# A change to a kernel

A Trainium2 kernel in raw Bass. Each change is traced through the code before it is run; then its result is given, and at the end why.

## The inputs

From the reference program:

~~~python
D_MODEL = 1024
BATCH = 1
SEQ = 1024
DEPTH = 1
CTX_LEN = 256
GRID_W = 64
D_MIX = D_MODEL
RET_HEADS = 4
RET_DK = 64
RET_DV = 128
D_RET_QK = RET_HEADS * RET_DK
D_RET_V = RET_HEADS * RET_DV
FOURIER_GROUPS = 4
FOURIER_CH = 128
D_FOURIER = FOURIER_GROUPS * FOURIER_CH
D_IN = 2 * D_RET_QK + 3 * D_RET_V + D_FOURIER
D_FF = 2816
RET_CHUNK = 128
ROPE_BASE = 10000.0
N_MOD = 9
EPS = 1e-6
kernel_name = "hybrid_retention_fourier_macaron_dit_block"
_drawn_inputs = setup_inputs
def setup_inputs(seed: int = 0) -> dict:
    key = jax.random.key(seed)
    ks = jax.random.split(key, 18)
    f32 = jnp.float32
    nrm = lambda k, shape, s: (jax.random.normal(k, shape, f32) * s)
    gain = lambda k, shape: 1.0 + 0.02 * jax.random.normal(k, shape, f32)
    base_decay = jnp.log(1.0 - 2.0 ** (-5.0 - jnp.arange(RET_HEADS, dtype=f32)))
    ret_log_decay = base_decay[None, None, :] * (1.0 + 0.05 * jax.random.normal(ks[11], (DEPTH, 2, RET_HEADS), f32))
    return {
        "x": nrm(ks[0], (BATCH, SEQ, D_MODEL), 1.0),
        "c": nrm(ks[1], (BATCH, D_MODEL), 1.0),
        "ctx": nrm(ks[2], (BATCH, CTX_LEN, D_MODEL), 1.0),
        "c_ctx": nrm(ks[3], (D_MODEL,), 1.0),
        "w_mod": nrm(ks[4], (DEPTH, D_MODEL, N_MOD * D_MODEL), 0.5 * D_MODEL ** -0.5),
        "b_mod": nrm(ks[5], (DEPTH, N_MOD * D_MODEL), 0.02),
        "norm_ffn1": gain(ks[6], (DEPTH, D_MODEL)),
        "w13_ffn1": nrm(ks[7], (DEPTH, D_MODEL, 2 * D_FF), D_MODEL ** -0.5),
        "w2_ffn1": nrm(ks[8], (DEPTH, D_FF, D_MODEL), D_FF ** -0.5),
        "norm_mix": gain(ks[9], (DEPTH, D_MODEL)),
        "w_in": nrm(ks[10], (DEPTH, D_MODEL, D_IN), D_MODEL ** -0.5),
        "ret_log_decay": ret_log_decay,
        "w_out": nrm(ks[12], (DEPTH, D_MIX, D_MODEL), D_MIX ** -0.5),
        "norm_ffn2": gain(ks[13], (DEPTH, D_MODEL)),
        "w13_ffn2": nrm(ks[14], (DEPTH, D_MODEL, 2 * D_FF), D_MODEL ** -0.5),
        "w2_ffn2": nrm(ks[15], (DEPTH, D_FF, D_MODEL), D_FF ** -0.5),
        "norm_final": gain(ks[16], (D_MODEL,)),
    }
def setup_inputs(seed=0):
    import zlib
    import numpy as np
    out = dict(_drawn_inputs(seed))
    spreads = {}
    factors = {'norm_ffn1': 8.0, 'norm_mix': 32.967, 'norm_ffn2': 22.326, 'norm_final': 8.366}
    for name, (base, spread) in spreads.items():
        noise = np.random.default_rng([zlib.crc32(name.encode()), seed]).standard_normal(out[name].shape)
        drawn = base * np.exp(spread * noise) if base else spread * noise
        out[name] = __import__('jax').numpy.asarray(drawn.astype(out[name].dtype))
    for name, factor in factors.items():
        out[name] = (out[name] * factor).astype(out[name].dtype)
    return out
~~~

## The kernel

This version passes the check below. Parts that the changes do not touch are left out, as marked.

~~~python
from contextlib import ExitStack
import numpy as np
import concourse.bass as bass
from concourse import mybir
from concourse.alu_op_type import AluOpType as ALU
F32 = mybir.dt.float32
F32R = mybir.dt.float32r
ACT = mybir.ActivationFunctionType
P = 128
D = 1024
KT = D // P
SEQ, CTX = 1024, 256
# ... lines 13 to 17 left out
H, DK, DV = 4, 64, 128
FG, FC = 4, 128
CH = 128
NCH, NCC = SEQ // CH, CTX // CH
# ... lines 22 to 24 left out
HALF = 512
NQ = SEQ // 4
UP_UNITS = 6
U_FFN1 = 0
U_MIX = U_FFN1 + UP_UNITS * GROUPS
MIX_GROUPS = (("fu", 4), ("kc", 0), ("vc", 1), ("qk", 0), ("v", 1), ("gf", 2), ("gb", 3))
U_DFT = U_MIX + 4 * len(MIX_GROUPS)
# ... lines 32 to 38 stand in the diff
    def __init__(self, tag, u0, chunks, gate, with_mods):
        self.tag, self.u0, self.chunks, self.gate, self.with_mods = tag, u0, chunks, gate, with_mods
        self.C = len(chunks)
        self.spans = ((0, 3, 2), (3, NMOD - 2, 1), (NMOD - 2, GROUPS - 1, 0)) if with_mods else ((0, GROUPS - 1, 0),)
class Norm:
    def __init__(self, tag, chunks, shift, scale, gain):
        self.tag, self.chunks, self.shift, self.scale, self.gain = tag, chunks, shift, scale, gain
# ... lines 46 to 71 left out
def build(nc, t):
    ctx = ExitStack()
    with ctx:
        sem = lambda name: ctx.enter_context(nc.semaphore(name))
        slab = ctx.enter_context(nc.sbuf_tensor("slab", [P, 53000], F32))
        base = slab_offset(nc, slab)
        def place(name, words, offset, dtype=F32, shape=None):
            return nc.alloc_sbuf_tensor_at(name, [P, words] if shape is None else [P, *shape], dtype,
                                           offset=base + 4 * offset)
        o = 0
        h_lat = place("h_lat", 0, o, shape=[KT, SEQ]); o += KT * SEQ
        O_HCTX = o
# ... lines 84 to 90 left out
        O_R = o
# ... lines 92 to 99 left out
        def small(name, *shape):
            nonlocal o
            words = int(np.prod(shape))
            x = place(name, 0, o, shape=list(shape)); o += words + (-words) % 8
            return x
        mods = small("mods", NMOD, KT, 2)
        b_mod = small("b_mod", NMOD * KT)
        gains = small("gains", 4, KT)
        cond = small("cond", KT, 2)
        acol = small("acol", 3, KT, 2)
# ... lines 110 to 117 stand in the diff
        rs = small("rs", 2 * H)
        nmr = small("nmr", 2 * H)
        ones = small("ones", P)
        ident = small("ident", P)
        chan = small("chan", 2 * FC)
        O_ROPE = o
        rope = small("rope", NCH, 2, DK // 2)
        rtmp = small("rtmp", 2, 2 * H, DK // 2)
# ... lines 126 to 128 left out
        qk = place("qk", 0, O_R, shape=[NCH, HALF])
        ab_out = place("ab_out", 0, O_R, shape=[4, UNIT])
        kc = place("kc", 0, O_R + 4096, shape=[NCC, H * DK])
        v = place("v", 0, O_R + 4608, shape=[NCH + NCC, HALF])
        ut = place("ut", 0, O_R + 4608, shape=[FG, SEQ])
        gbuf_a = place("gbuf_a", 0, O_R + 9728, shape=[2, HALF])
        gbuf_b = place("gbuf_b", 0, O_HCTX, shape=[4, HALF])
        q = O_X
        ret_hi = place("ret_hi", 0, q, F32R, [H, SEQ]); q += H * SEQ
# ... lines 138 to 154 stand in the diff
        df_lo = place("df_lo", 0, q, F32R, [4, UNIT]); q += 4096
        z_hi = place("z_hi", 0, q, F32R, [4, 2, 2, FC]); q += 2048
        z_lo = place("z_lo", 0, q, F32R, [4, 2, 2, FC]); q += 2048
        assert q <= O_X + 2 * KT * TOK
        four_hi = place("four_hi", 0, O_R, F32R, [FG, SEQ])
        four_lo = place("four_lo", 0, O_R + 4096, F32R, [FG, SEQ])
        abuf = place("abuf", 0, O_R + 8192, shape=[4, 2, 2, FC])
        zf = place("zf", 0, O_HCTX, shape=[4, 2, 2, FC])
        ebuf = place("ebuf", 0, O_ROPE, shape=[2, 2, 2, FC])
        ps = ctx.enter_context(nc.psum_tensor("ps", [P, 8, HALF], F32))
        ab_dram = nc.dram_tensor("ab_dram", (NCH, P, UNIT), F32).ap()
        gate_dram = nc.dram_tensor("gate_dram", (NCH, P, 2, HALF), F32).ap()
        stage_in = [sem(f"stage_in{i}") for i in range(SLOTS)]
        hi_done, lo_done, mix_unit = sem("hi_done"), sem("lo_done"), sem("mix_unit")
        mod_in = [sem(f"mod_in{i}") for i in range(2)]
        mod_mm, mod_ready = sem("mod_mm"), sem("mod_ready")
        gate_ready = sem("gate_ready")
        mod_chain = sem("mod_chain")
        ctx_in, x_in, small_in, cond_ready, ones_set = (sem(n) for n in ("ctx_in", "x_in", "small_in", "cond_ready", "ones_set"))
        pre_in = [sem(f"pre_in{i}") for i in range(4)]
        rope_in = sem("rope_in")
        dve_step, act_prep = sem("dve_step"), sem("act_prep")
        FFN = [Ffn("1", U_FFN1, ALL, 0, True), Ffn("2", U_FFN2, LAT, 1, False)]
        for f in FFN:
            f.up_done, f.silu_done, f.mult_done, f.ghi_done, f.glo_done, f.down_done, f.acc_done = (
                sem(n + f.tag) for n in ("up_done", "silu_done", "mult_done", "ghi_done", "glo_done", "down_done", "acc_done"))
# ... lines 181 to 186 left out
        for tag, chunks, shift, scale, gain in (("a", ALL, 0, 1, 0), ("m", ALL, 3, 4, 1), ("b", LAT, 6, 7, 2), ("f", LAT, None, None, 3)):
# ... lines 188 to 190 left out
            n.total = [place(f"total{c}_{tag}", 0, at, shape=[chunks[c][1]]) for c, at in enumerate(sums)]
            n.scaled = [place(f"scaled{j}_{tag}", 0, at, shape=[HALF]) for j, at in enumerate(scaled)]
            n.sq, n.add, n.stat, n.var, n.root, n.rec, n.t, n.hi, n.lo = (
                sem(s + "_" + tag) for s in ("n_sq", "n_add", "n_stat", "n_var", "n_root", "n_rec", "n_t", "n_hi", "n_lo"))
            NORM[tag] = n
        mix_mm, mix_act, mix_dve = sem("mix_mm"), sem("mix_act"), sem("mix_dve")
        ab_spill = [sem(f"ab_spill{i}") for i in range(4)]
        gate_spill = [sem(f"gate_spill{i}") for i in range(6)]
# ... lines 199 to 206 stand in the diff
            sem(n) for n in ("ab_in", "z_done", "zhi_done", "zlo_done", "f_mm", "fhi_done", "flo_done"))
        out_mm, out_acc = sem("out_mm"), sem("out_acc")
        fin_done, stored = sem("fin_done"), sem("stored")
        block = ctx.enter_context(nc.Block())
# ... lines 211 to 213 left out
        outs = []
# ... lines 215 to 227 left out
        for n, (kind, i, banks, who) in enumerate(outs):
# ... lines 229 to 241 left out
        def _(sp):
            def unit(u, src, more=0):
                s = u % SLOTS
                sp.wait_ge(lo_done, more + (u - SLOTS + 1 + LO_BIAS))
                sp.dma_start(stage[:, s, :], src).then_inc(stage_in[s], 16)
# ... lines 247 to 253 stand in the diff
                sp.dma_start(h_lat[:, m:m + 2, :], t["x"][m:m + 2].rearrange("m p c -> p m c")).then_inc(x_in, 16)
            sp.dma_start(h_ctx[:, :, :], t["ctx"].rearrange("m p c -> p m c")).then_inc(ctx_in, 16)
            for n in range(4):
                sp.dma_start(mod_pre[:, 4 * n:4 * n + 4, :],
                             t["w_mod01"][4 * n:4 * n + 4].rearrange("n p c -> p n c")).then_inc(pre_in[n], 16)
            def mod_row(group, k):
                sp.wait_ge(mod_chain, KT * group + (k + 1))
# ... lines 261 to 284 left out
            for g, (name, cols) in enumerate(MIX_GROUPS):
                for u in range(4):
                    unit(U_MIX + 4 * g + u, t["w_in"][cols, u])
                if g == 0:
                    sp.wait_ge(NORM["m"].lo, KT * 3)
                    sp.dma_start(rope[:, :, :, :], t["rope"]).then_inc(rope_in, 16)
# ... lines 291 to 297 stand in the diff
                if i >= 2:
                    sp.wait_ge(y_done, i - 1)
                sp.dma_start(gin[:, i % 2, :, :], gate_dram[i]).then_inc(gate_in[i % 2], 16)
            unit(U_DFT + 3, t["dft"][3])
            for n in range(4):
                sp.wait_ge(ab_spill[n], 16 * 2)
            for g in range(FG):
                if g == 0:
                    sp.wait_ge(y_mm, NCH)
                    sp.wait_ge(ylo_done, NCH)
                else:
                    sp.wait_ge(z_done, g)
# ... lines 310 to 317 left out
            for c in range(2):
                for m in range(KT):
                    sp.wait_ge(fin_done, c * KT + m + 1)
                    sp.dma_start(t["out"][m, :, c * HALF:(c + 1) * HALF], h_lat[:, m, c * HALF:(c + 1) * HALF]).then_inc(stored, 16)
            sp.wait_ge(stored, 16 * 2 * KT)
        @block.tensor
        def _(pe):
            def sum_partitions(n, c):
                size = n.chunks[c][1]
                pe.wait_ge(n.add, n.added[c])
# ... lines 328 to 330 left out
            def mod_tile(w, col):
                for k in range(KT):
                    mm = pe.matmul(col, w[:, k * P:(k + 1) * P], cond[:, k, :], start=(k == 0), stop=(k == KT - 1))
                return mm
            def ffn(f, n, behind):
                C = f.C
                def down(i, c, m):
                    start, size, _ = f.chunks[c]
                    s4, s5 = (ring(f.u0 + u) % SLOTS for u in (4, 5))
                    step = c * KT + m
# ... lines 341 to 350 left out
                    for j, s in enumerate((s4, s5)):
                        mm = mm3(pe, ps[:, b, 0:size], w_hi[:, s, w], w_lo[:, s, w],
                                 g_hi[:, j, start:start + size], g_lo[:, j, start:start + size], j == 0, j == 1)
                    mm.then_inc(f.down_done, 1)
                def body(i, mod, last=False):
                    for u in range(4):
                        s = ring(f.u0 + u) % SLOTS
                        pe.wait_ge(lo_done, UP_UNITS * i + (f.u0 + u + 1 + LO_BIAS))
                        for c, (start, size, _) in enumerate(f.chunks):
# ... lines 360 to 366 left out
                            for k in range(KT):
# ... lines 368 to 370 left out
                                mm = mm3(pe, ps[:, b, 0:size], w_hi[:, s, w], w_lo[:, s, w],
                                         x_hi[:, k, start:start + size], x_lo[:, k, start:start + size], k == 0, k == KT - 1)
                            mm.then_inc(f.up_done, 1)
                    if mod:
                        pe.wait_ge(mod_chain, KT * i + (KT + 2))
                        pe.wait_ge(mod_ready, i + 2)
                        for n_ in range(KT):
                            for which in range(mod):
                                acc = mod_acc_ctx if which else mod_acc_lat
                                mm = pe.matmul(ps[:, 6, 2 * n_ + which:2 * n_ + which + 1], acc[:, n_ * P:(n_ + 1) * P],
# ... lines 381 to 398 left out
            for n in range(2 * KT):
                if n % 4 == 0:
                    pe.wait_ge(pre_in[n // 4], 16)
                mm = mod_tile(mod_pre[:, n, :], ps[:, 4 + n // KT, 2 * (n % KT):2 * (n % KT) + 2])
# ... lines 403 to 413 left out
            for g, (name, _) in enumerate(MIX_GROUPS):
                for u in range(4):
# ... lines 416 to 418 left out
                    for kk in range(2):
# ... lines 420 to 427 left out
                        for n in range(n_out):
# ... lines 429 to 431 left out
                            if name == "fu":
                                fg, c = n // 2, n % 2
                                w = slice(w0 + fg * FC, w0 + (fg + 1) * FC)
                                mm = mm3(pe, ps[:, n, :], w_hi[:, s, w], w_lo[:, s, w],
                                         x_hi[:, k, c * HALF:(c + 1) * HALF], x_lo[:, k, c * HALF:(c + 1) * HALF], k == 0, k == KT - 1)
                            else:
# ... lines 438 to 440 left out
                                mm = mm3(pe, ps[:, bank, 0:w.stop - w.start], x_hi[:, k, tok], x_lo[:, k, tok],
                                         w_hi[:, s, w], w_lo[:, s, w], k == 0, k == KT - 1)
                            if k == KT - 1:
                                mm.then_inc(mix_mm, 1)
                    if u < 3:
                        mm.then_inc(mix_unit, 1)
                if name == "vc":
# ... lines 448 to 450 left out
                    for n in range(NCH):
                        banks_free("ab", n)
                        for fg in range(FG):
                            mm = pe.matmul(ps[:, 4 + 2 * (n % 2) + fg // 2, (fg % 2) * 2 * FC:(fg % 2 + 1) * 2 * FC],
                                           ut[:, fg, n * P:(n + 1) * P], chan[:, :], start=True, stop=True)
# ... lines 456 to 488 stand in the diff
            for i in range(NCH):
                pe.wait_ge(t_act, i + 1)
# ... lines 491 to 516 stand in the diff
            for fg in range(FG):
                pe.wait_ge(zlo_done, fg + 1)
                for s in range(4):
# ... lines 520 to 523 left out
                    for ta in range(4):
                        w = z_hi[:, s, ta // 2, ta % 2, :], z_lo[:, s, ta // 2, ta % 2, :]
                        cols = slice(s * NQ, (s + 1) * NQ)
                        mm = mm3(pe, ps[:, b, 0:NQ], *w, df_hi[:, ta, cols], df_lo[:, ta, cols], ta == 0, ta == 3)
                    mm.then_inc(f_mm, 1)
            pe.wait_ge(flo_done, 4 * FG)
            for m in range(KT):
# ... lines 531 to 533 left out
                for c in range(2):
# ... lines 535 to 537 left out
                    cols = slice(c * HALF, (c + 1) * HALF)
                    for k in range(KT):
                        xh, xl = (ret_hi[:, k, cols], ret_lo[:, k, cols]) if k < H else (four_hi[:, k - H, cols], four_lo[:, k - H, cols])
                        w = slice(k * P, (k + 1) * P)
                        mm = mm3(pe, ps[:, n % 4, :], w_hi[:, s, w], w_lo[:, s, w], xh, xl, k == 0, k == KT - 1)
                    mm.then_inc(out_mm, 1)
# ... lines 544 to 547 left out
        def _(act):
# ... lines 549 to 553 left out
            def square(n, c, m):
                if m == 0:
                    dst = n.total[c][:, :]
                else:
# ... lines 558 to 560 left out
                    dst = n.square[r % 2][:, 0:n.chunks[c][1]]
# ... lines 562 to 609 left out
                with act.Fori(0, GROUPS - 1) as i:
                    body(i, False)
                body(GROUPS - 1, True)
# ... lines 613 to 619 stand in the diff
            n = NORM["a"]
            act.wait_ge(x_in, 16 * KT // 2)
            for c in range(2):
# ... lines 623 to 635 left out
            def copy_out(kind, i):
                mm, who, _, _ = order[kind, i]
                if who != "a":
                    return
                act.wait_ge(mix_mm, mm)
                if kind == "fu":
                    act.activation(ut[:, i // 2, (i % 2) * HALF:(i % 2 + 1) * HALF], ps[:, i, :], ACT.Copy).then_inc(mix_act, 1)
                elif kind == "kc":
                    act.activation(kc[:, i, :], ps[:, i, 0:H * DK], ACT.Copy, scale=DK ** -0.5).then_inc(mix_act, 1)
                elif kind == "vc":
                    act.activation(v[:, NCH + i, :], ps[:, 2 + i, :], ACT.Copy).then_inc(mix_act, 1)
# ... lines 647 to 653 left out
                elif kind == "qk":
# ... lines 655 to 658 left out
                    act.activation(qk[:, i, H * DK:HALF], ps[:, i, H * DK:HALF], ACT.Copy, scale=DK ** -0.5).then_inc(mix_act, 1)
                elif kind == "v":
                    act.activation(v[:, i, :], ps[:, i, :], ACT.Copy).then_inc(mix_act, 1)
                else:
                    n = i + (NCH if kind == "gb" else 0)
                    if n >= 6:
                        act.wait_ge(gate_spill[n % 6], 16 * (n // 6))
                    gb = gbuf_a[:, n % 6, :] if n % 6 < 2 else gbuf_b[:, n % 6 - 2, :]
                    act.activation(gb, ps[:, i, :], ACT.Silu).then_inc(mix_act, 1)
                    act.wait_ge(mix_act, order[kind, i][2])
                    act.dma_start(gate_dram[i, :, n // NCH, :], gb).then_inc(gate_spill[n % 6], 16)
            for g, (name, _) in enumerate(MIX_GROUPS):
# ... lines 671 to 678 left out
                if U + 3 < U_DFT:
                    act.wait_ge(mix_mm, order[name, n_out - 1][0])
                    hi(U + 3)
# ... lines 682 to 725 stand in the diff
                hi(U_DFT + u, dst=df_hi[:, u, :])
            for u in range(3):
                hi(U_OUT + u)
            for fg in range(FG):
# ... lines 730 to 732 left out
                act.activation(z_hi[:, :, :, :, :], zf[:, :, :, :, :], ACT.Copy).then_inc(zhi_done, 1)
                for s in range(4):
                    n = 4 * fg + s
                    act.wait_ge(f_mm, n + 1)
                    act.activation(four_hi[:, fg, s:SEQ:4], ps[:, n % 8, 0:NQ], ACT.Copy).then_inc(fhi_done, 1)
# ... lines 738 to 751 left out
        def _(pool):
            pool.memset(ones[:, :], 1.0).then_inc(ones_set, 1)
            def lo(u, i=None, dst=None, src=None):
# ... lines 755 to 758 left out
                pool.tensor_tensor(b, stage[:, s, :], a.bitcast(F32), ALU.subtract).then_inc(lo_done, 1)
            def add_square(n, c, m):
# ... lines 761 to 764 left out
                if r:
                    pool.wait_ge(n.add, r)
                pool.tensor_tensor(n.total[c][:, :], n.total[c][:, :], n.square[r % 2][:, 0:n.chunks[c][1]], ALU.add).then_inc(n.add, 1)
# ... lines 768 to 782 left out
                    add_square(NORM["a"], c, m)
            for u in range(SLOTS):
                lo(u)
# ... lines 786 to 791 stand in the diff
                lo(U_OUT + u)
            for fg in range(FG):
                pool.wait_ge(zhi_done, fg + 1)
                pool.tensor_tensor(z_lo[:, :, :, :, :].rearrange("p a b c d -> p (a b c d)"),
                                   zf[:, :, :, :, :].rearrange("p a b c d -> p (a b c d)"),
                                   z_hi[:, :, :, :, :].bitcast(F32).rearrange("p a b c d -> p (a b c d)"), ALU.subtract).then_inc(zlo_done, 1)
# ... lines 798 to 803 left out
        def _(dve):
            steps = [0]
            def step(ins):
                steps[0] += 1
                ins.then_inc(dve_step, 1)
                dve.wait_ge(dve_step, steps[0])
# ... lines 810 to 851 left out
            def ffn(f, behind):
# ... lines 853 to 873 left out
                def body(i, mod, last=False):
# ... lines 875 to 896 left out
                    if mod:
# ... lines 898 to 900 left out
                        dve.tensor_scalar(ghalf[:, 0, :, :], mods[:, 2, :, :], 0.5, None, ALU.mult).then_inc(gate_ready, 1)
# ... lines 902 to 921 left out
            dve.memset(rtmp[:, 0, 0, 1:2], 0.0).then_inc(mod_chain, 2)
            dve.memset(rtmp[:, 0, 0, 2:3], 0.0).then_inc(FFN[0].acc_done, 2 * 3)
            dve.memset(rtmp[:, 0, 0, 3:4], 0.0).then_inc(FFN[1].acc_done, 2 * 2)
# ... lines 925 to 933 stand in the diff
                rsqrt(n, c)
            for i in range(2):
                dve.wait_ge(mod_mm, i + 1)
# ... lines 937 to 943 left out
            def copy_out(kind, i):
                mm, who, _, _ = order[kind, i]
                if who != "d":
                    return
                dve.wait_ge(mix_mm, mm)
                if kind == "fu":
                    dve.tensor_copy(ut[:, i // 2, (i % 2) * HALF:(i % 2 + 1) * HALF], ps[:, i, :]).then_inc(mix_dve, 1)
                elif kind == "vc":
                    dve.tensor_copy(v[:, NCH + i, :], ps[:, 2 + i, :]).then_inc(mix_dve, 1)
                elif kind == "qk":
# ... lines 954 to 957 left out
                    dve.tensor_scalar(qk[:, i, H * DK:HALF], ps[:, i, H * DK:HALF], DK ** -0.5, None, ALU.mult).then_inc(mix_dve, 1)
                elif kind == "v":
                    dve.tensor_copy(v[:, i, :], ps[:, i, :]).then_inc(mix_dve, 1)
            def rotate(i):
# ... lines 962 to 971 left out
                dve.tensor_tensor(heads[:, :, 1, :], heads[:, :, 1, :], rtmp[:, 1, :, :], ALU.add).then_inc(rope_done, 1)
                dve.wait_ge(rope_done, i + 1)
            for g, (name, _) in enumerate(MIX_GROUPS):
                if name in ("gf", "gb"):
                    continue
                for i in range(NCC if name in ("kc", "vc") else 8):
                    copy_out(name, i)
                if name == "qk":
# ... lines 980 to 1041 stand in the diff
                step(a)
                dve.tensor_scalar(rs[:, :], mv[:, :, 1], EPS, None, ALU.add).then_inc(var_done, 1)
# ... lines 1044 to 1059 stand in the diff
                step(dve.tensor_tensor(ebuf[:, :, :, :, :].rearrange("p j t a c -> p (j t a c)"), x02, x13, ALU.add))
                step(dve.tensor_tensor(x13, x02, x13, ALU.subtract))
                if fg:
                    dve.wait_ge(zlo_done, fg)
                e0, e1, d0, d1 = ebuf[:, 0, :, :, :], ebuf[:, 1, :, :, :], abuf[:, 2, :, :, :], abuf[:, 3, :, :, :]
                flat = lambda a: a.rearrange("p t a c -> p (t a c)")
                dve.tensor_tensor(flat(zf[:, 0, :, :, :]), flat(e0), flat(e1), ALU.add)
# ... lines 1067 to 1070 left out
                dve.tensor_tensor(zf[:, 3, :, 1, :], d0[:, :, 1, :], d1[:, :, 0, :], ALU.subtract).then_inc(z_done, 1)
# ... lines 1072 to 1081 left out
            for m in range(KT):
                for c in range(2):
# ... lines 1084 to 1086 left out
                    dve.scalar_tensor_tensor(hh, ps[:, n % 4, :], mods[:, 5, m, 0:1], hh, ALU.mult, ALU.add).then_inc(out_acc, 1)
# ... lines 1088 to 1095 left out
def constants():
    f = np.float32
    pos = np.arange(CH, dtype=np.float64)
    n_freq = DK // 4
    inv = (f(10000.0) ** (-np.arange(n_freq, dtype=f) / f(n_freq))).astype(f)
    tok = np.arange(SEQ)
# ... lines 1102 to 1110 stand in the diff
    k = 4 * np.arange(NQ)[None, None, :] + np.arange(4)[None, :, None]
    a = 2 * np.pi * (n * k % SEQ) / SEQ
    dft = np.stack([np.cos(a), -np.sin(a)], 0).reshape(2, 2, P, 4 * NQ).transpose(1, 0, 2, 3).reshape(4, P, 4 * NQ)
# ... lines 1114 to 1122 stand in the diff
           norm_ffn2, w13_ffn2, w2_ffn2, norm_final):
    import concourse.bacc as bacc
    from concourse.bass_utils import run_bass_kernel_spmd
    A = lambda a: np.asarray(a)
# ... lines 1127 to 1152 left out
~~~

## The check

Each version is built for the chip and then run in the instruction-level simulator with its race detector on. The run must end, and the outputs must be finite and agree with the reference within bounds. A version can fail by a data race, a semaphore race, a deadlock, NaN or inf, wrong values, a read of memory that it has not written, or a refusal by the build. The simulator fills memory that was never written with NaN and refuses most reads of bytes that still belong to an earlier tile.

## Change 1, to the kernel above

~~~diff
--- before.py
+++ after.py
@@ -32,7 +32,10 @@
 U_OUT = U_DFT + 4
 U_FFN2 = U_OUT + KT
 U_END = U_FFN2 + UP_UNITS * GROUPS
+STATES = tuple(range(NCC)) + tuple(NCC + c for j in range(NCH // 2) for c in (j, NCH - 1 - j))
 LO_BIAS = SLOTS
+def by_parity(hd):
+    return (hd % 2) * (H // 2) + hd // 2
 def ring(u):
     return u if u < U_DFT else u - 4
 class Ffn:
@@ -110,8 +113,8 @@
         atmp = small("atmp", KT, 2)
         ghalf = small("ghalf", 2, KT, 2)
         lg = small("lg", 2, H)
-        pvec = small("pvec", 2, 2)
-        zx = small("zx", 2, 2, H)
+        pvec = small("pvec", 2)
+        zeta = small("zeta", 2, H)
         dcs = small("dcs", H)
         stats = small("stats", 2 * H, 6)
         mv = small("mv", 2 * H, 2)
@@ -138,17 +141,18 @@
         ret_lo = place("ret_lo", 0, q, F32R, [H, SEQ]); q += H * SEQ
         O_TMP = q
         ust = place("ust", 0, q, shape=[NCH + NCC, H * DV]); q += (NCH + NCC) * H * DV
-        qx = place("qx", 0, q, shape=[H, P]); q += 512
-        qT = place("qT", 0, q, shape=[H, CH]); q += 512
-        kT = place("kT", 0, q, shape=[H, CH]); q += 512
+        qq = place("qq", 0, q, shape=[H, 2, DK]); q += 512
         qxT = place("qxT", 0, q, shape=[2, H, CH]); q += 1024
+        xiT = place("xiT", 0, q, shape=[H, CH]); q += 512
         pr = place("pr", 0, q, shape=[2, H, CH])
-        dmask = place("dmask", 0, q, shape=[2, 2, CH]); q += 1024
-        on = place("on", 0, q, shape=[2, H, DV])
-        kz = place("kz", 0, q, shape=[2, H, P]); q += 1024
+        masks = place("masks", 0, q, shape=[5, CH]); q += 1024
+        on = place("on", 0, q, shape=[2, 2, H, DV])
+        kz = place("kz", 0, q, shape=[2, H, P]); q += 2048
         gin = place("gin", 0, q, shape=[2, 2, HALF]); q += 2048
-        y = place("y", 0, q, shape=[H, DV]); q += 512
         assert q <= O_X + 2 * KT * TOK
+        qT = place("qT", 0, O_HCTX, shape=[H, CH])
+        kT = place("kT", 0, O_HCTX + 512, shape=[2, CH])
+        y = place("y", 0, O_HCTX + 768, shape=[2, H, DV])
         dm = place("dm", 0, O_R + 9728, shape=[2, H, CH])
         q = O_TMP
         df_hi = place("df_hi", 0, q, F32R, [4, UNIT]); q += 4096
@@ -199,8 +203,9 @@
         rope_done = sem("rope_done")
         mask_in, dm_exp, dm_done = sem("mask_in"), sem("dm_exp"), sem("dm_done")
         kz_done, u_mm, u_ev, rec_done = sem("kz_done"), sem("u_mm"), sem("u_ev"), sem("rec_done")
-        qx_done, t_mm, t_act, t_dve = sem("qx_done"), sem("t_mm"), sem("t_act"), sem("t_dve")
+        qq_done, t_mm, t_act, t_dve = sem("qq_done"), sem("t_mm"), sem("t_act"), sem("t_dve")
         s_mm, p_done, o_mm, var_done, root_done, rs_done = (sem(n) for n in ("s_mm", "p_done", "o_mm", "var_done", "root_done", "rs_done"))
+        xi_done, gated = sem("xi_done"), sem("gated")
         on_done, y_done, y_mm, yhi_done, ylo_done = (sem(n) for n in ("on_done", "y_done", "y_mm", "yhi_done", "ylo_done"))
         gate_in = [sem(f"gate_in{i}") for i in range(2)]
         ab_in, z_done, zhi_done, zlo_done, f_mm, fhi_done, flo_done = (
@@ -247,7 +252,7 @@
             sp.dma_start(cond[:, :, :], t["cond"]).then_inc(small_in, 16)
             sp.dma_start(b_mod[:, :], t["b_mod"]).then_inc(small_in, 16)
             sp.dma_start(gains[:, :, :], t["gains"]).then_inc(small_in, 16)
-            for dst, name in ((ident[:, :], "ident"), (chan[:, :], "chan"), (pvec[:, :, :], "pvec")):
+            for dst, name in ((ident[:, :], "ident"), (chan[:, :], "chan"), (pvec[:, :], "pvec")):
                 sp.dma_start(dst, t[name]).then_inc(small_in, 16)
             sp.dma_start(lg[:, :, :], t["lg"]).then_inc(small_in, 16)
             for m in range(0, KT, 2):
@@ -291,7 +296,7 @@
             for u in range(3):
                 unit(U_DFT + u, t["dft"][u])
             sp.wait_ge(mix_mm, len(outs))
-            sp.dma_start(dmask[:, :, :, :], t["dmask"]).then_inc(mask_in, 16)
+            sp.dma_start(masks[:, :], t["masks"]).then_inc(mask_in, 16)
             for n in range(6):
                 sp.wait_ge(gate_spill[n], 16 * len(range(n, 2 * NCH, 6)))
             for i in range(NCH):
@@ -456,33 +461,31 @@
                         mm.then_inc(mix_mm, 1)
             pe.wait_ge(mix_act, MIX_A)
             pe.wait_ge(mix_dve, MIX_D)
-            for st in range(NCC + NCH):
-                pe.wait_ge(kz_done, st + 1)
-                if st >= 2:
-                    pe.wait_ge(u_ev, st - 1)
+            for n, st in enumerate(STATES):
+                pe.wait_ge(kz_done, n + 1)
+                if n >= 2:
+                    pe.wait_ge(u_ev, n - 1)
                 for hd in range(H):
-                    mm = pe.matmul(ps[:, st % 2, hd * DV:(hd + 1) * DV], kz[:, st % 2, hd, :],
+                    mm = pe.matmul(ps[:, 4 + n % 2, hd * DV:(hd + 1) * DV], kz[:, n % 2, hd, :],
                                    v[:, (NCH + st) if st < NCC else st - NCC, hd * DV:(hd + 1) * DV], start=True, stop=True)
                 mm.then_inc(u_mm, 1)
-            pe.wait_ge(u_ev, NCC + NCH)
             def turn(i):
-                pe.wait_ge(qx_done, i + 1)
+                pe.wait_ge(qq_done, i + 1)
                 if i:
                     pe.wait_ge(t_act, i)
                     pe.wait_ge(t_dve, i)
                 for hd in range(H):
-                    pe.transpose(ps[0:DK, 0, hd * CH:(hd + 1) * CH], qk[:, i, hd * DK:(hd + 1) * DK], ident[:, :])
-                for hd in range(H):
-                    pe.transpose(ps[0:DK, 1, hd * CH:(hd + 1) * CH], qk[:, i, (H + hd) * DK:(H + hd + 1) * DK], ident[:, :])
-                for hd in range(H):
-                    mm = pe.transpose(ps[:, 2, hd * CH:(hd + 1) * CH], qx[:, hd, :], ident[:, :])
+                    pe.transpose(ps[:, 0, hd * CH:(hd + 1) * CH], qq[:, hd, :, :].rearrange("p s c -> p (s c)"), ident[:, :])
+                for pair in range(H // 2):
+                    k = slice(H * DK + pair * P, H * DK + (pair + 1) * P)
+                    mm = pe.transpose(ps[:, 1, pair * CH:(pair + 1) * CH], qk[:, i, k], ident[:, :])
                 mm.then_inc(t_mm, 1)
             def turn_y(i):
                 pe.wait_ge(y_done, i + 1)
                 if i:
                     pe.wait_ge(ylo_done, i)
                 for hd in range(H):
-                    mm = pe.transpose(ps[:, 6, hd * DV:(hd + 1) * DV], y[:, hd, :], ident[:, :])
+                    mm = pe.transpose(ps[:, 3, hd * DV:(hd + 1) * DV], y[:, i % 2, hd, :], ident[:, :])
                 mm.then_inc(y_mm, 1)
             pe.wait_ge(rope_done, NCH)
             turn(0)
@@ -491,26 +494,29 @@
                 if i:
                     pe.wait_ge(p_done, i)
                 for hd in range(H):
-                    mm = pe.matmul(ps[:, 3, hd * CH:(hd + 1) * CH], kT[0:DK, hd, :], qT[0:DK, hd, :], start=True, stop=True)
+                    rows = slice((hd % 2) * DK, (hd % 2 + 1) * DK)
+                    cols = slice((2 + hd // 2) * CH, (3 + hd // 2) * CH)
+                    mm = pe.matmul(ps[:, 1 + hd % 2, cols], kT[rows, hd // 2, :], qT[rows, hd, :], start=True, stop=True)
                 mm.then_inc(s_mm, 1)
                 if i < NCH - 1:
                     turn(i + 1)
                 pe.wait_ge(p_done, i + 1)
                 pe.wait_ge(t_dve, i + 1)
-                if i:
-                    pe.wait_ge(on_done, i)
-                else:
+                if i >= 2:
+                    pe.wait_ge(on_done, i - 1)
+                elif i == 0:
                     pe.wait_ge(rec_done, NCH)
                 for d in range(2):
                     rows = slice(d * DK, (d + 1) * DK)
                     prev = 1 + (i if d == 0 else NCH - 1 - i)
                     for hd in range(H):
-                        o_ = ps[:, 4 + d, hd * DV:(hd + 1) * DV]
-                        pe.matmul(o_, pr[:, d, hd, :], v[:, i, hd * DV:(hd + 1) * DV], start=True, stop=False)
+                        o_ = ps[:, 4 + 2 * (i % 2) + d, hd * DV:(hd + 1) * DV]
+                        pe.matmul(o_, pr[:, d, by_parity(hd), :], v[:, i, hd * DV:(hd + 1) * DV], start=True, stop=False)
                         mm = pe.matmul(o_, qxT[rows, i % 2, hd, :], ust[rows, prev, hd * DV:(hd + 1) * DV], start=False, stop=True)
                 mm.then_inc(o_mm, 1)
-                if i:
-                    turn_y(i - 1)
+                if i >= 2:
+                    turn_y(i - 2)
+            turn_y(NCH - 2)
             turn_y(NCH - 1)
             pe.wait_ge(lo_done, U_DFT + 4 + LO_BIAS)
             pe.wait_ge(ylo_done, NCH)
@@ -613,7 +619,7 @@
             act.wait_ge(small_in, 16 * 7)
             act.activation(cond[:, :, :], cond[:, :, :], ACT.Silu).then_inc(cond_ready, 1)
             act.wait_ge(dve_step, 1)
-            act.activation(zx[:, :, :, :], zx[:, :, :, :], ACT.Exp).then_inc(act_prep, 1)
+            act.activation(zeta[:, :, :], zeta[:, :, :], ACT.Exp).then_inc(act_prep, 1)
             for d in range(2):
                 rows = slice(d * DK, (d + 1) * DK)
                 act.activation(dcs[rows, :], lg[rows, d, :], ACT.Exp, scale=float(CH)).then_inc(act_prep, 1)
@@ -682,44 +688,51 @@
                 if name == "vc":
                     for i in range(NCH):
                         copy_out("ab", i)
-            act.wait_ge(mask_in, 16)
-            act.wait_ge(gate_spill[0], 16 * len(range(0, 2 * NCH, 6)))
-            act.wait_ge(gate_spill[1], 16 * len(range(1, 2 * NCH, 6)))
-            for d in range(2):
-                for hd in range(H):
-                    act.activation(dm[:, d, hd, :], dmask[:, 0, d, :], ACT.Exp, scale=lg[:, d, hd:hd + 1]).then_inc(dm_exp, 1)
-            for st in range(NCC + NCH):
+            for n, st in enumerate(STATES):
                 fw = st
                 bw = NCC - 1 - st if st < NCC else NCC + NCH - 1 - (st - NCC)
-                act.wait_ge(u_mm, st + 1)
-                act.activation(ust[0:DK, fw, :], ps[0:DK, st % 2, :], ACT.Copy)
-                act.activation(ust[DK:P, bw, :], ps[DK:P, st % 2, :], ACT.Copy).then_inc(u_ev, 1)
+                act.wait_ge(u_mm, n + 1)
+                act.activation(ust[0:DK, fw, :], ps[0:DK, 4 + n % 2, :], ACT.Copy)
+                act.activation(ust[DK:P, bw, :], ps[DK:P, 4 + n % 2, :], ACT.Copy).then_inc(u_ev, 1)
+                if n == 1:
+                    act.wait_ge(mask_in, 16)
+                    for n_ in range(6):
+                        act.wait_ge(gate_spill[n_], 16 * len(range(n_, 2 * NCH, 6)))
+                if n >= 2:
+                    d, hd = divmod(n - 2, H)
+                    act.activation(dm[:, d, by_parity(hd), :], masks[:, d, :], ACT.Exp, scale=lg[:, d, hd:hd + 1]).then_inc(dm_exp, 1)
+            for d in range(2):
+                rows = slice(d * DK, (d + 1) * DK)
+                for hd in range(H):
+                    act.activation(xiT[rows, hd, :], masks[rows, 4, :], ACT.Exp, scale=lg[rows, d, hd:hd + 1]).then_inc(xi_done, 1)
             def turned(i):
                 act.wait_ge(t_mm, i + 1)
-                act.activation(qT[0:DK, :, :], ps[0:DK, 0, :].rearrange("p (h c) -> p h c", h=H), ACT.Copy)
-                act.activation(kT[0:DK, :, :], ps[0:DK, 1, :].rearrange("p (h c) -> p h c", h=H), ACT.Copy).then_inc(t_act, 1)
-            def y_hi(i):
-                act.wait_ge(y_mm, i + 1)
-                act.activation(ret_hi[:, :, i * CH:(i + 1) * CH], ps[:, 6, :].rearrange("p (h c) -> p h c", h=H), ACT.Copy)\
-                    .then_inc(yhi_done, 1)
-            turned(0)
-            for i in range(NCH):
-                if i < NCH - 1:
-                    turned(i + 1)
+                act.activation(qT[:, :, :], ps[:, 0, :].rearrange("p (h c) -> p h c", h=H), ACT.Copy)
+                act.activation(kT[:, :, :], ps[:, 1, 0:2 * CH].rearrange("p (h c) -> p h c", h=2), ACT.Copy).then_inc(t_act, 1)
+            def normalise(i):
                 act.wait_ge(var_done, i + 1)
                 act.activation(rs[:, :], rs[:, :], ACT.Sqrt).then_inc(root_done, 1)
-                if i:
-                    y_hi(i - 1)
                 act.wait_ge(rs_done, i + 1)
-                if i:
-                    act.wait_ge(y_done, i)
+                if i >= 2:
+                    act.wait_ge(y_done, i - 1)
                 for d in range(2):
                     for hd in range(H):
                         n = d * H + hd
-                        a = act.activation(on[:, d, hd, :], ps[:, 4 + d, hd * DV:(hd + 1) * DV], ACT.Identity,
+                        a = act.activation(on[:, i % 2, d, hd, :], ps[:, 4 + 2 * (i % 2) + d, hd * DV:(hd + 1) * DV], ACT.Identity,
                                            scale=rs[:, n:n + 1], bias=nmr[:, n:n + 1])
                 a.then_inc(on_done, 1)
-            y_hi(NCH - 1)
+            def y_hi(i):
+                act.wait_ge(y_mm, i + 1)
+                act.activation(ret_hi[:, :, i * CH:(i + 1) * CH], ps[:, 3, :].rearrange("p (h c) -> p h c", h=H), ACT.Copy)\
+                    .then_inc(yhi_done, 1)
+            turned(0)
+            for i in range(NCH + 2):
+                if i < NCH - 1:
+                    turned(i + 1)
+                if 1 <= i <= NCH:
+                    normalise(i - 1)
+                if i >= 2:
+                    y_hi(i - 2)
             act.wait_ge(ylo_done, NCH)
             act.wait_ge(rec_done, NCH)
             for u in range(4):
@@ -786,6 +799,29 @@
             ffn(FFN[0], NORM["m"])
             for u in range(U_MIX + SLOTS, U_DFT):
                 lo(u)
+            def twice(i):
+                if i:
+                    pool.wait_ge(t_mm, i)
+                q_ = qk[:, i, 0:H * DK].rearrange("p (h c) -> p h c", h=H)
+                pool.tensor_copy(qq[:, :, 0, :], q_)
+                pool.tensor_copy(qq[:, :, 1, :], q_).then_inc(qq_done, 1)
+            def gate(i):
+                pool.wait_ge(on_done, i + 1)
+                pool.wait_ge(gate_in[i % 2], 16 * (i // 2 + 1))
+                o2 = on[:, i % 2, :, :, :].rearrange("p d h c -> p d (h c)")
+                pool.tensor_tensor(o2, o2, gin[:, i % 2, :, :], ALU.mult).then_inc(gated, 1)
+                pool.wait_ge(gated, i + 1)
+                if i >= 2:
+                    pool.wait_ge(y_mm, i - 1)
+                pool.tensor_tensor(y[:, i % 2, :, :], on[:, i % 2, 0, :, :], on[:, i % 2, 1, :, :], ALU.add).then_inc(y_done, 1)
+            pool.wait_ge(rope_done, NCH)
+            pool.wait_ge(mix_mm, len(outs))
+            twice(0)
+            twice(1)
+            for i in range(NCH):
+                if i < NCH - 2:
+                    twice(i + 2)
+                gate(i)
             for u in range(4):
                 lo(U_DFT + u, dst=df_lo[:, u, :], src=df_hi[:, u, :])
             for u in range(3):
@@ -925,9 +961,8 @@
             dve.memset(rtmp[:, 0, 0, 4:5], 0.0).then_inc(FFN[0].glo_done, 3)
             dve.memset(rtmp[:, 0, 0, 5:6], 0.0).then_inc(FFN[1].glo_done, 2)
             dve.wait_ge(small_in, 16 * 7)
-            for kind in range(2):
-                for d in range(2):
-                    zz = dve.tensor_scalar(zx[:, kind, d, :], lg[:, d, :], pvec[:, kind, d:d + 1], None, ALU.mult)
+            for d in range(2):
+                zz = dve.tensor_scalar(zeta[:, d, :], lg[:, d, :], pvec[:, d:d + 1], None, ALU.mult)
             step(zz)
             n = NORM["a"]
             for c in range(3):
@@ -980,62 +1015,51 @@
                     dve.wait_ge(rope_in, 16)
                     for i in range(NCH):
                         rotate(i)
-            dve.wait_ge(mask_in, 16)
-            for d in range(2):
-                dve.wait_ge(dm_exp, H * (d + 1))
-                dve.tensor_tensor(dm[:, d, :, :], dm[:, d, :, :], dmask[:, 1, d, :].unsqueeze(1).to_broadcast([P, H, CH]), ALU.mult)\
-                    .then_inc(dm_done, 1)
             dve.wait_ge(act_prep, 3)
             dve.wait_ge(mix_act, MIX_A)
-            for st in range(NCC + NCH):
-                k = (kc[:, st, :] if st < NCC else qk[:, st - NCC, H * DK:HALF]).rearrange("p (h c) -> p h c", h=H)
-                if st >= 2:
-                    dve.wait_ge(u_mm, st - 1)
-                for d in range(2):
-                    kk = dve.tensor_tensor(kz[:, st % 2, :, d * DK:(d + 1) * DK], k,
-                                           zx[:, 0, d, :].unsqueeze(2).to_broadcast([P, H, DK]), ALU.mult)
-                kk.then_inc(kz_done, 1)
-            dve.wait_ge(u_ev, NCC + NCH)
-            for j in range(NCH):
+            dve.wait_ge(mix_mm, len(outs))
+            def state(j):
                 if j:
                     dve.wait_ge(rec_done, j)
                 for hd in range(H):
                     e = slice(hd * DV, (hd + 1) * DV)
                     a = dve.scalar_tensor_tensor(ust[:, j + 1, e], ust[:, j, e], dcs[:, hd:hd + 1], ust[:, j + 1, e], ALU.mult, ALU.add)
                 a.then_inc(rec_done, 1)
-            def decayed_q(i):
-                qq = qk[:, i, 0:H * DK].rearrange("p (h c) -> p h c", h=H)
-                if i:
-                    dve.wait_ge(t_mm, i)
+            for n, st in enumerate(STATES):
+                k = (kc[:, st, :] if st < NCC else qk[:, st - NCC, H * DK:HALF]).rearrange("p (h c) -> p h c", h=H)
+                if n >= 2:
+                    dve.wait_ge(u_mm, n - 1)
                 for d in range(2):
-                    a = dve.tensor_tensor(qx[:, :, d * DK:(d + 1) * DK], qq, zx[:, 1, d, :].unsqueeze(2).to_broadcast([P, H, DK]), ALU.mult)
-                a.then_inc(qx_done, 1)
+                    kk = dve.tensor_tensor(kz[:, n % 2, :, d * DK:(d + 1) * DK], k,
+                                           zeta[:, d, :].unsqueeze(2).to_broadcast([P, H, DK]), ALU.mult)
+                kk.then_inc(kz_done, 1)
+            for d in range(2):
+                dve.wait_ge(dm_exp, H * (d + 1))
+                dve.tensor_tensor(dm[:, d, :, :], dm[:, d, :, :], masks[:, 2 + d, :].unsqueeze(1).to_broadcast([P, H, CH]), ALU.mult)\
+                    .then_inc(dm_done, 1)
+            dve.wait_ge(u_ev, NCC + NCH)
+            for j in range(NCH):
+                state(j)
             def turned(i):
                 dve.wait_ge(t_mm, i + 1)
-                dve.tensor_copy(qxT[:, i % 2, :, :], ps[:, 2, :].rearrange("p (h c) -> p h c", h=H)).then_inc(t_dve, 1)
-            def y_lo(i):
-                dve.wait_ge(yhi_done, i + 1)
-                cc = slice(i * CH, (i + 1) * CH)
-                dve.tensor_tensor(ret_lo[:, :, cc], ps[:, 6, :].rearrange("p (h c) -> p h c", h=H), ret_hi[:, :, cc].bitcast(F32), ALU.subtract)\
-                    .then_inc(ylo_done, 1)
-            dve.wait_ge(dm_done, 2)
-            decayed_q(0)
-            turned(0)
-            for i in range(NCH):
+                if i >= 2:
+                    dve.wait_ge(o_mm, i - 1)
+                dve.tensor_tensor(qxT[:, i % 2, :, :], ps[:, 0, :].rearrange("p (h c) -> p h c", h=H), xiT[:, :, :], ALU.mult)\
+                    .then_inc(t_dve, 1)
+            def decayed(i):
                 dve.wait_ge(s_mm, i + 1)
                 if i:
                     dve.wait_ge(o_mm, i)
                 for d in range(2):
-                    a = dve.tensor_tensor(pr[:, d, :, :], ps[:, 3, :].rearrange("p (h c) -> p h c", h=H), dm[:, d, :, :], ALU.mult)
+                    a = dve.tensor_tensor(pr[:, d, :, :].rearrange("p (e n) c -> p e (n c)", e=2), ps[:, 1:3, 2 * CH:4 * CH],
+                                          dm[:, d, :, :].rearrange("p (e n) c -> p e (n c)", e=2), ALU.mult)
                 a.then_inc(p_done, 1)
-                if i < NCH - 1:
-                    decayed_q(i + 1)
-                    turned(i + 1)
+            def moments(i):
                 dve.wait_ge(o_mm, i + 1)
                 if i:
                     dve.wait_ge(on_done, i)
                 for n in range(2 * H):
-                    a = dve.bn_stats(stats[:, n, :], ps[:, 4 + n // H, (n % H) * DV:(n % H + 1) * DV])
+                    a = dve.bn_stats(stats[:, n, :], ps[:, 4 + 2 * (i % 2) + n // H, (n % H) * DV:(n % H + 1) * DV])
                 step(a)
                 for n in range(2 * H):
                     a = dve.bn_aggr(mv[:, n, :], stats[:, n, :])
@@ -1044,16 +1068,23 @@
                 dve.wait_ge(root_done, i + 1)
                 step(dve.reciprocal(rs[:, :], rs[:, :]))
                 dve.scalar_tensor_tensor(nmr[:, :], mv[:, :, 0], -1.0, rs[:, :], ALU.mult, ALU.mult).then_inc(rs_done, 1)
-                if i:
-                    y_lo(i - 1)
-                dve.wait_ge(on_done, i + 1)
-                dve.wait_ge(gate_in[i % 2], 16 * (i // 2 + 1))
-                o2 = on[:, :, :, :].rearrange("p d h c -> p d (h c)")
-                step(dve.tensor_tensor(o2, o2, gin[:, i % 2, :, :], ALU.mult))
-                if i:
-                    dve.wait_ge(y_mm, i)
-                dve.tensor_tensor(y[:, :, :], on[:, 0, :, :], on[:, 1, :, :], ALU.add).then_inc(y_done, 1)
-            y_lo(NCH - 1)
+            def y_lo(i):
+                dve.wait_ge(yhi_done, i + 1)
+                cc = slice(i * CH, (i + 1) * CH)
+                dve.tensor_tensor(ret_lo[:, :, cc], ps[:, 3, :].rearrange("p (h c) -> p h c", h=H), ret_hi[:, :, cc].bitcast(F32), ALU.subtract)\
+                    .then_inc(ylo_done, 1)
+            dve.wait_ge(dm_done, 2)
+            dve.wait_ge(xi_done, 2 * H)
+            turned(0)
+            for i in range(NCH + 3):
+                if i < NCH:
+                    decayed(i)
+                if i < NCH - 1:
+                    turned(i + 1)
+                if i >= 3:
+                    y_lo(i - 3)
+                if 1 <= i <= NCH:
+                    moments(i - 1)
             def butterflies(fg):
                 dve.wait_ge(ab_in, 16 * (fg + 1))
                 x02, x13 = abuf[:, 0:2, :, :, :].rearrange("p j t a c -> p (j t a c)"), abuf[:, 2:4, :, :, :].rearrange("p j t a c -> p (j t a c)")
@@ -1102,9 +1133,9 @@
     ang = np.concatenate([(tok // 64).astype(f)[:, None] * inv, (tok % 64).astype(f)[:, None] * inv], axis=-1).astype(np.float64)
     rope = np.stack([np.cos(ang), np.sin(ang)], 1).astype(f)
     diff = pos[None, :] - pos[:, None]
-    dmask = np.stack([np.stack([np.maximum(diff, 0), np.maximum(-diff, 0)]),
-                      np.stack([diff >= 0, diff <= 0])]).astype(f)
-    pvec = np.stack([np.stack([CH - 1 - pos, pos]), np.stack([pos + 1, CH - pos])]).astype(f)
+    xi = np.concatenate([np.tile(pos + 1, (DK, 1)), np.tile(CH - pos, (DK, 1))])
+    masks = np.stack([np.maximum(diff, 0), np.maximum(-diff, 0), diff >= 0, diff <= 0, xi], 1).astype(f)
+    pvec = np.stack([CH - 1 - pos, pos], 1).astype(f)
     a = 2 * np.pi * np.outer(np.arange(FC), np.arange(FC)) / FC
     chan = np.concatenate([np.cos(a), np.sin(a)], 1) / np.sqrt(SEQ * FC)
     n = np.arange(NQ)[:, None, None]
@@ -1114,9 +1145,9 @@
     return {
         "ident": np.eye(P, dtype=f),
         "chan": chan.astype(f),
-        "pvec": np.ascontiguousarray(pvec.transpose(2, 0, 1)),
+        "pvec": pvec,
         "rope": np.ascontiguousarray(rope.reshape(NCH, P, 2, DK // 2).transpose(1, 0, 2, 3)),
-        "dmask": np.ascontiguousarray(dmask.transpose(2, 0, 1, 3)),
+        "masks": masks,
         "dft": np.ascontiguousarray(dft.astype(f)),
     }
 def kernel(x, c, ctx, c_ctx, w_mod, b_mod, norm_ffn1, w13_ffn1, w2_ffn1, norm_mix, w_in, ret_log_decay, w_out,
~~~

### Trace

1. The hunks in diff order.
 - `STATES` and `by_parity` are added.
 - `pvec` becomes [P,2]. `zx` becomes `zeta` [P,2,4].
 - The O_TMP layout changes: `qq`, `xiT` and `masks` are new, and `on` is doubled. `qT`, `kT` and `y` move to O_HCTX.
 - `qq_done`, `xi_done` and `gated` are new semaphores.
 - SP loads `masks`.
 - PE puts states in banks 4-5, q in 0, k in 1 columns 0:256, scores in 1-2 columns 256:512, y in 3, and outputs in 4-7.
 - ACT interleaves `dm` with the states, builds `xiT`, and runs a skewed loop.
 - Pool takes over q duplication and gating.
 - DVE is reordered, and `constants` is rebuilt.

2. Space in O_TMP, in words after `ust`. Old: 512·3+1024+1024+1024+2048+512 = 7168. New: `qq` 512, `qxT` 1024, `xiT` 512, `masks`/`pr` 1024, `on`/`kz` 2048, `gin` 2048, which is 7168. The assertion still holds. `masks` uses 640 of its 1024 words and `kz` 1024 of its 2048. At O_HCTX, `y` ends at 768+1024 = 1792, inside the 2048 words that `gbuf_b` spans.

3. Are the aliases ordered?
 - `qT`/`kT` over `gbuf_b`: ACT waits all six `gate_spill` counts (3,3,3,3,2,2 times 16) at `n == 1`, before `turned(0)`. This also covers `dm` over `gbuf_a`. `y` follows through `on_done`.
 - `pr` over `masks`: `decayed(0)` follows `dve.wait_ge(dm_done, 2)` and `dve.wait_ge(xi_done, 2 * H)`. Eight xi activations give 8.
 - `on` over `kz`: `normalise(0)` needs `var_done`, then `o_mm`, then `rec_done`, which follows all `u_ev`.
 - `kz` and `qq` over the old x operands: DVE and Pool each wait `mix_mm` at `len(outs)`.
 - `df_hi` and later buffers follow `ylo_done` at NCH, which implies the last `y_mm`, `y_done` and `o_mm`. These close.

4. Constants. `np.stack([...], 1)` gives (128,5,128), matching `masks`; `pvec` is (128,2). Rows 0-63 of `xi` are pos+1 and rows 64-127 are CH-pos, the old kind-1 values. `xiT` uses matching rows of `lg`, so multiplying the transposed doubled q gives the old decayed q. The masks keep `diff = i - j`. Values agree.

5. States. `STATES` is 0,1,2,9,3,8,4,7,5,6, ten entries. At n=2, PE waits `u_ev` ≥ 1 before reusing bank 4; DVE waits `u_mm` ≥ 1 before reusing `kz` slot 0. For st=9, ACT writes forward slot 9 and backward slot 2, as before. `dm` covers n-2 = 0..7, eight increments for `dm_exp` ≥ 4 and 8. The removed PE wait on `u_ev` is replaced by `rec_done` ≥ 8 at i=0 before banks 4-5 are written. Closed.

6. Head order. Even heads write bank 1, odd heads bank 2, at block 2+hd//2. `ps[:, 1:3, 2 * CH:4 * CH]` is therefore ordered by (parity, hd//2), which is `by_parity`; `dm` and the PE read of `pr` use the same index. K transposes put the odd head at rows 64-127 and doubled q exists there, so the operands' partitions match. Pool touches only SBUF.

7. Is there a cycle?
 - i=0: Pool's `twice(2)` waits `t_mm` 2, produced by `turn(1)` from `qq_done` 2; `twice(1)` already gave it.
 - i=2: `turn(3)` needs `twice(3)`, after `gate(0)`, after `normalise(0)` in ACT's trip 1. That needs `moments(0)` in DVE's trip 1 and `t_mm` 3 from PE's trip 1.
 - i=3: `turn_y(1)` needs `ylo_done` 1, from DVE's trip 3, from `y_hi(0)` in ACT's trip 2, from `turn_y(0)` in PE's trip 2.
 - Tail: `y_lo(7)` falls in DVE trip 10 and `y_hi(7)` in ACT trip 9, both inside the ranges. `turn_y(7)` needs `ylo_done` 7 from trip 9.
 No cycle.

8. Slot reuse. `qxT[i % 2]` waits `o_mm` i-1, `pr` waits `o_mm` i, and output banks wait `on_done` i-1. `y[i % 2]` waits `y_mm` i-1, `on[i % 2]` waits `y_done` i-1, and `gin` waits `y_done` i-1. `rs`, `nmr` and `mv` wait `on_done` i. Bytes are protected.

9. Are whole banks protected? PE's trip i issues scores into bank 1 columns 256:512, `mm.then_inc(s_mm, 1)`, then immediately `turn(i + 1)`. That writes `ps[:, 1, pair * CH:(pair + 1) * CH]`, columns 0:256 of the same bank, all partitions. Its waits are `qq_done` i+2, `t_act` i+1 and `t_dve` i+1. At i=0 these are 2, 1, 1: `twice(1)`, ACT `turned(0)` and DVE `turned(0)`, all possible before `decayed(0)` runs. `decayed(0)` waits only `s_mm` ≥ 1 and reads bank 1 columns 256:512. The wait `p_done` i+1 stands after `turn(i + 1)`, too late to order it. So a PE write and a DVE read of bank 1 are unordered on disjoint columns, for i = 0..6. The old code had scores alone in bank 3.

10. Is there another such pair? After `t_mm` i+1, ACT's `turned` reads `ps[:, 0, :]` into `qT` and DVE's `turned` reads the same `ps[:, 0, :]` into `qxT`. Neither waits for the other. Formerly DVE read bank 2 and ACT banks 0-1. The Trainium skill (PSUM) says that two different engines in one bank and 32-partition quadrant collide even at disjoint columns, reads against reads included, with no arbitration, and that the guard must be by bank × quadrant.

11. Could the skew separate them anyway? At i=0, both bank 0 readers are released by the same `t_mm` increment; nothing in the waits separates them. For bank 1, transposes may follow the scores directly on PE while `s_mm` releases DVE. Only timing could keep them apart.

12. Ranking. Values, space, aliases and progress hold. The standing fault is bank sharing without order: bank 0 read by ACT and DVE from the first `turned(0)`, then bank 1 written by `turn(1)` against `decayed(0)`. Byte ranges of the write and read do not overlap, so a detector that looks only at bytes would let both go; one that counts bank conflicts meets them on the first chunk. The forecast is a PSUM bank conflict, with real doubt over how finely banks are tracked.

Verdict before the run: it fails with a data race (chance of passing: 46 in 100).

### Result

The version failed with a data race.

~~~text
PsumBankConflict: PSUM bank conflict (core 0): DVE READ(ps) and the earlier Activation READ(ps) both use PSUM bank 0, partitions 0-31, and nothing orders them: the earlier instruction is Activation instruction #436 and engine DVE is only synchronized with Activation instructions through #435.
Prior Instruction I-6625 : ACT Activation wait:S[t_mm]>=1 out=[dt.float32@qT_106_set:[[512, 128], [1, 512]]] in=[dt.float32@ps_set:[[4096, 128], [1, 512]], 0, 1, 0] func=ActivationFunctionType.Copy 
Current Instruction I-8709 : DVE TensorTensor wait:S[t_mm]>=1 out=[dt.float32@qxT_99_set:[[1024, 128], [1, 512]]] in=[dt.float32@ps_set:[[4096, 128], [1, 512]], dt.float32@xiT_100_set:[[512, 128], [1, 512]]] op=AluOpType.mult  update:S[t_dve]++1
~~~

## Trying a fix

Step 10 found this: Activation instruction #436, the `qT` copy, and the DVE multiply into `qxT` both read bank 0, released by `t_mm` ≥ 1, while DVE has seen Activation only through #435. Step 9's bank 1 pair is the same slip, so both need an order.

~~~diff
--- before.py
+++ after.py
@@ -499,7 +499,7 @@
                     mm = pe.matmul(ps[:, 1 + hd % 2, cols], kT[rows, hd // 2, :], qT[rows, hd, :], start=True, stop=True)
                 mm.then_inc(s_mm, 1)
+                pe.wait_ge(p_done, i + 1)
                 if i < NCH - 1:
                     turn(i + 1)
-                pe.wait_ge(p_done, i + 1)
                 pe.wait_ge(t_dve, i + 1)
                 if i >= 2:
@@ -1045,4 +1045,5 @@
                 if i >= 2:
                     dve.wait_ge(o_mm, i - 1)
+                dve.wait_ge(t_act, i + 1)
                 dve.tensor_tensor(qxT[:, i % 2, :, :], ps[:, 0, :].rearrange("p (h c) -> p h c", h=H), xiT[:, :, :], ALU.mult)\
                     .then_inc(t_dve, 1)
~~~

DVE reads bank 0 only after both ACT copies, and PE transposes into bank 1 only after `decayed(i)` has read the scores. Neither wait closes a cycle: `decayed(i)` needs only PE's scores and work of earlier trips, and ACT's `turned(i + 1)` needs nothing from DVE's `turned(i + 1)`. Banks 3 to 7 already pass in order. The remaining risk is a value or alias fault that the early stop hid. Chance of passing: 88 in 100.

The patched version passed the check.

The run confirms that the two waits together pass; the patched version was not run on a chip. The bank 0 wait cures the reported fault. No run tested the move of `p_done` alone, so that hunk rests on step 9. The patch gives up both overlaps: ACT with DVE on the transposes, and `turn(i + 1)` with `decayed(i)`. The `t_act` wait also covers the `kT` copy, slightly more than bank 0 needs. ACT could instead wait for `t_dve` before its `qT` copy; no run tested that order.

## Why change 1 failed

The deciding rule, from the message and the Trainium skill's PSUM page, is that a wait must order two engines in one bank and quadrant, even when both read. Before the change, separate banks protected the pair: ACT evacuated banks 0 and 1, DVE bank 2.

On a chip the two reads can collide when they overlap in time. The skill measured `PSUM_COLLISION` on 20/20 executes with overlapping streams, and colliding reads mostly returned wrong data.

The trace in hindsight. Step 10 decided the case by naming the exact pair on bank 0, and step 11 showed that one `t_mm` increment releases both readers. The result settles step 12's doubt: the checker tracks banks and partitions and flags two reads.

Step 9's bank 1 pair was not reported, as the first run stopped at bank 0. It follows from the code. Steps 9 and 10 missed a third pair: ACT's `kT` copy in `turned(i + 1)` reads bank 1 after `t_mm` i+2, and nothing ordered it against the read of bank 1 in `decayed(i)`. The patched version orders both bank 1 pairs, because `turn(i + 1)`, and so its `t_mm` increment, comes after the wait on `p_done` i+1.

To carry over. When a change lets a second engine read a PSUM bank that another engine already evacuates, or packs two products into one bank, check that a wait orders every pair of engines per bank and quadrant, reads included.
